# A change to a kernel

A Trainium2 kernel in raw Bass. Each change is traced through the code before it is run; then its result is given, and at the end why.

## The inputs

From the reference program:

~~~python
D_MODEL = 1024
BATCH = 1
SEQ = 512
DEPTH = 1
N_META = 16
BLOCK = 128
META_PAD = BLOCK - N_META
HEAD_DIM = 64
SB_HEADS = (D_MODEL // 2) // HEAD_DIM
RWKV_HEADS = (D_MODEL // 2) // HEAD_DIM
SB_WIDTH = SB_HEADS * HEAD_DIM
RWKV_WIDTH = RWKV_HEADS * HEAD_DIM
MIX_WIDTH = SB_WIDTH + RWKV_WIDTH
D_FF = 2816
W_LORA = 32
A_LORA = 32
G_LORA = 96
N_RWKV_COLS = 3 * RWKV_WIDTH + W_LORA + A_LORA + G_LORA
IN_COLS = 3 * SB_WIDTH + N_RWKV_COLS
RMS_EPS = 1e-6
LNX_EPS = 64e-5
GRID_W = 64
A_HEADS = 4
B_HEADS = 8
NA_ROWS_MAX = 8
NA_COLS = 16
C_HEADS = 8
C_KV_HEADS = 2
WINDOW = 128
T5_BUCKETS = 32
T5_MAX_DIST = 128
N_BRANCH = 3
BRANCH_W = 512
A_COLS = 3 * A_HEADS * 2 * HEAD_DIM
B_COLS = 3 * B_HEADS * HEAD_DIM
C_COLS = (C_HEADS + 2 * C_KV_HEADS) * HEAD_DIM
IN_COLS_2 = A_COLS + B_COLS + C_COLS
EPS = 1e-6
NEG = -1e30
_drawn_inputs = setup_inputs
def setup_inputs(seed=0):
    out = dict(first_inputs(seed))
    for name, value in second_inputs(seed + 1).items():
        if name != "x":
            out[name + "_2"] = value
    return out
def setup_inputs(seed=0):
    import zlib
    import numpy as np
    out = dict(_drawn_inputs(seed))
    spreads = {}
    factors = {'ffn1_norm': 4.651,
     'mix_norm': 2.909,
     'rwkv_w_up': 3.522,
     'rwkv_k_k': 20.167,
     'rwkv_k_a': 2.77,
     'rwkv_lnx_w': 21.291,
     'rwkv_lnx_b': 21.362,
     'ffn2_norm': 6.824,
     'lambda_q2_2': 4.614,
     'lambda_k2_2': 175.288,
     'subln_gain_2': 2.885,
     'sink_logits_2': 66.333,
     'norm_ffn2_2': 3.049}
    for name, (base, spread) in spreads.items():
        noise = np.random.default_rng([zlib.crc32(name.encode()), seed]).standard_normal(out[name].shape)
        drawn = base * np.exp(spread * noise) if base else spread * noise
        out[name] = __import__('jax').numpy.asarray(drawn.astype(out[name].dtype))
    for name, factor in factors.items():
        out[name] = (out[name] * factor).astype(out[name].dtype)
    return out
~~~

## The kernel

This version passes the check below. Parts that the changes do not touch are left out, as marked.

~~~python
import itertools
import math
from contextlib import ExitStack
import numpy as np
import concourse.bass as bass
from concourse import mybir
F32 = mybir.dt.float32
F32R = mybir.dt.float32r
ALU = mybir.AluOpType
ACT = mybir.ActivationFunctionType
AX = mybir.AxisListType
D = 1024
DT = D // 128
# ... lines 14 to 40 left out
NREL = L + SEQ - 1
# ... lines 42 to 45 left out
    at = 0
    for name, n in [("ffn1_norm", 8), ("mix_norm", 8), ("ffn2_norm", 8), ("final_norm", 8),
                    ("mu", 12), ("mu_wa", 1), ("mu_g", 1), ("w0", 4), ("a0", 4), ("k_k", 4),
                    ("k_a", 4), ("r_k", 4), ("lnx_w", 4), ("lnx_b", 4), ("norm_ffn1_2", 8),
                    ("norm_mix_2", 8), ("norm_ffn2_2", 8), ("final_norm_2", 8), ("subln", 1),
                    ("lq1", 1), ("lk1", 1), ("lq2", 1), ("lk2", 1)]:
        VECS[name] = at
        at += n
    return at
NVEC = _vec_columns()
LEVELS = [2, 4, 8, 16, 32]
CONSTS = {name: 128 * i for i, name in enumerate(
    ["ident", "ones", "pair_ones", "sb_mask", "head_of", "of_head_0", "of_head_1", "of_head_2", "of_head_3", "center"])}
C_CHUNK = 128 * len(CONSTS)
CHUNK = {name: C_CHUNK + 64 * i for i, name in enumerate(
    ["neg_strict", "incl", "strict", "incl_again", "first_t", "first_u", "ident", "ident_again"]
    + [f"level_{b}" for b in LEVELS])}
C_RESET = C_CHUNK + 64 * len(CHUNK)
NCONST = C_RESET + L
def shape_constants():
    c = np.zeros((128, NCONST), np.float32)
    p, f = np.arange(128)[:, None], np.arange(128)[None, :]
    def put(name, m):
        c[:, CONSTS[name]:CONSTS[name] + 128] = m
    put("ident", p == f)
    put("ones", 1)
    put("pair_ones", p // CH == f // CH)
    put("center", (p == f) - (p // CH == f // CH) / CH)
    put("head_of", f % 32 == 2 * (f // 32) + p // CH)
    for i in range(4):
        put(f"of_head_{i}", p % 32 == 2 * i + f // CH)
    put("sb_mask", np.where(f == 127, -NEG, np.where(f < p, 0.0, NEG)))
    def put_chunk(name, m):
        c[:, CHUNK[name]:CHUNK[name] + CH] = m
    s, t = p % CH, np.arange(CH)[None, :]
    put_chunk("neg_strict", np.where(s < t, -1.0, 0.0))
    put_chunk("strict", s < t)
    for name in ("incl", "incl_again"):
        put_chunk(name, s <= t)
    put_chunk("first_t", np.where((s // 2 == t // 2) & (s % 2 == 1) & (t % 2 == 0), -1.0, 0.0))
    put_chunk("first_u", np.where((s // 2 == t // 2) & (s % 2 == 0) & (t % 2 == 1), -1.0, 0.0))
    for name in ("ident", "ident_again"):
        put_chunk(name, s == t)
    for b in LEVELS:
        put_chunk(f"level_{b}", (s // (2 * b) == t // (2 * b)) & (s // b % 2 == 0) & (t // b % 2 == 1))
    reset = np.ones(L, np.float32)
    reset[0] = 0
    reset[NM::CH] = 0
    c[:, C_RESET:C_RESET + L] = reset
    return c
def bucket_onehot():
    rel = 511 - np.arange(NREL)
    n = np.abs(rel)
    nf = np.maximum(n, 1).astype(np.float32)
    large = 8 + (np.log(nf / np.float32(8)) / np.float32(math.log(16)) * np.float32(8)).astype(np.int32)
    bucket = np.where(rel > 0, 16, 0) + np.where(n < 8, n, np.minimum(large, 15))
    onehot = (np.arange(32)[:, None] == bucket[None]).astype(np.float32)
# ... lines 103 to 114 stand in the diff
    steps += [("part", 2, 0), ("p", last, 7), ("p", last, 3), ("p", last, 4), ("part", 2, 1)]
    return steps + [("down", 2, m) for m in range(DT)]
STEPS_OF_FFN = ffn_steps()
def ffn_ring(f):
    def downs(c):
        return [[("down", f, c, m)] for m in range(DT)]
    ring = [[("ab", f, 0)], [("c", f, 0), ("d", f, 0)], [("ab", f, 1)]]
    for n in range(FT - 1):
        ring += [[("e", f, n), ("c", f, n + 1)], [("g", f, n), ("d", f, n + 1)], [("f", f, n)]]
        if n + 1 in BEFORE_DOWN:
            ring += downs(BEFORE_DOWN[n + 1])
        if n + 2 < FT:
            ring.append([("ab", f, n + 2)])
    last = downs(2)
    return ring + [[("e", f, FT - 1), ("g", f, FT - 1)]] + last[:1] + [[("f", f, FT - 1)]] + last[1:]
def t3_made(f, i):
    return 1 if f == 0 else 4 * f - 3 + i + 1
class Weights:
    def __init__(self, dram):
        stages = [("ffn", 0), [(name, i) for name, i in PROJECTIONS], [("w_out", m) for m in range(DT)], ("ffn", 1), ("ffn", 2)]
        second = []
        for name, n in (("a_q", 4), ("a_k", 4), ("a_v", 4), ("b_q", 4), ("b_k", 4), ("b_v", 4),
                        ("c_q", 4), ("c_v", 1), ("c_k", 2)):
            second += [(name, i) for i in range(n)]
        gates = []
        for m in range(DT):
            for b in BRANCHES:
                gates += [("w_gate_2", b * DT + m), ("w_branch_2", b * DT + m)]
        stages += [second, gates + [("w_out_2", m) for m in range(DT)], ("ffn", 3)]
        self.done, ring, steps = {}, [], 0
        for stage in stages:
            if stage[0] == "ffn":
                f = stage[1]
                ring += ffn_ring(f)
                for kind, x, y in STEPS_OF_FFN:
                    if kind == "p" or kind == "down":
                        steps += 1
                        self.done[kind, f, x, y] = steps
            else:
                ring += [[unit] for unit in stage]
                for unit in stage:
                    steps += 1
                    self.done[unit] = steps
        self.items, self.at, self.half, self.freed = [], {}, [], []
        pairs, last = [], 0
        for held in ring:
            for x, item in enumerate(held):
                self.at[item] = len(self.items)
                self.items.append(item)
                value = 0
                if item[0] == "f":
                    self.half.append((NSPLIT, None))
                    value, last = last, self.done["p", item[1], item[2], 4]
                else:
                    self.half.append((len(pairs) % NSPLIT, x if len(held) == 2 else None))
# ... lines 170 to 172 left out
                self.freed.append(max(value, self.freed[-1] if self.freed else 0))
            if held[0][0] != "f":
                pairs.append(held)
        self.order_loads(dram)
    def ends_of(self, held):
        step = {"c": 5, "d": 6, "e": 7, "g": 3}
# ... lines 179 to 184 left out
    def order_loads(self, dram):
# ... lines 186 to 188 left out
        def load(key, view, slot, rank, until):
            filled[slot] += 1
            self.loads.append((key, view))
# ... lines 192 to 220 left out
SEMAPHORES = (
# ... lines 222 to 224 left out
    + ["w_hi", "w_lo", "w_used",
       "n_hi", "n_lo", "sq", "acc", "rsum", "root", "inv", "spread", "rt",
# ... lines 227 to 256 left out
    at = {}
    for i, (name, _) in enumerate(takes):
        at[name] = (i % slots, takes[i - slots][1] if i >= slots else ("load", 0))
    return at
def pairs_in_turn(takes, released, first=0):
    at = {}
    for i, (name, end) in enumerate(takes):
        pair = (first + i) % 4
        at[name] = (pair, (released[2 * pair], released[2 * pair + 1]))
# ... lines 266 to 291 left out
    for u, step in mixer_order(units, "PE"):
# ... lines 293 to 302 left out
    for u, step in mixer_order(units, "ACT"):
# ... lines 304 to 317 left out
    for u, step in mixer_order(units, "DVE"):
# ... lines 319 to 341 left out
def build(nc, dram, out):
    ctx = ExitStack()
    with ctx:
# ... lines 345 to 357 left out
        X, at = place("X", 0, DT, L)
        WR, at = place("WR", at, NR, SLOT)
        WH, at = place("WH", at, NSPLIT, SLOT, dtype=F32R)
        WL, at = place("WL", at, NSPLIT, SLOT, dtype=F32R)
        CST, at = place("CST", at, NCONST)
        VEC, at = place("VEC", at, NVEC)
        RT, at = place("RT", at, L)
        TMP, at = place("TMP", at, 4, L)
        SM, at = place("SM", at, 64)
        ENDS, at = place("ENDS", at, 4, 1 + SEQ // CH)
# ... lines 368 to 370 left out
        NHI, at = place("NHI", at, DT, L, dtype=F32R)
        NLO, at = place("NLO", at, DT, L, dtype=F32R)
# ... lines 373 to 375 left out
        OPH, at = place("OPH", AT_N, 6, 4, HALF, dtype=F32R)
        OPL, at = place("OPL", at, 6, 4, HALF, dtype=F32R)
        HH_A, at = place("HH_A", at, HS // 2, L, dtype=F32R)
        FILLER, _ = place("FILLER", at, 512)
        HL_A, at = place("HL_A", at, HS // 2, L, dtype=F32R)
        T4H, at = place("T4H", at, 4, HALF, dtype=F32R)
        WH_LAST, at = place("WH_LAST", at, 512, dtype=F32R)
        WL_LAST, at = place("WL_LAST", at, 512, dtype=F32R)
        assert at <= FREE + 16 * L + 5 * SEQ
        HH_B, at = place("HH_B", FREE + 16 * L + 5 * SEQ, HS // 2, L, dtype=F32R)
        HL_B, at = place("HL_B", at, HS // 2, L, dtype=F32R)
        TMPU, at = place("TMPU", at, 2, L)
        META, at = place("META", at, 2, DT, NM)
        FOLD, at = place("FOLD", at, 24)
        T14, at = place("T14", FREE + 22 * L + 10 * SEQ, 4, HALF)
        G12, at = place("G12", at, 2, HALF)
        T2F, at = place("T2F", at, 4, HALF)
        T3F, at = place("T3F", at, 4, HALF)
        WR_MORE, _ = place("WR_MORE", at - 8 * HALF, NX, SLOT)
        SUMS, at = place("SUMS", at, 4, 512)
        T4L, at = place("T4L", at, 4, HALF, dtype=F32R)
        NEGS, at = place("NEGS", at, 4, 8)
        assert at <= total_cols // 8 * 8 - 2 * L
        PS = ctx.enter_context(nc.psum_tensor("PS", [128, 8, 512], F32))
        bias_rows = nc.dram_tensor("bias_rows", [2, 12, NREL], F32).ap()
        KEEP = FREE + DT * L
        Y_S, at = place("Y_S", FREE - 192, 4, L)
        AT_KAPPA = at
        assert AT_KAPPA + 4 * LP == KEEP
        QK, at = place("QK", KEEP, 8, L)
# ... lines 406 to 412 left out
        WA, at = place("WA", AT_RKV + 12 * LP, L)
# ... lines 414 to 419 left out
        LORA, at = place("LORA", AT_END, 2, 512)
        KROOT, at = place("KROOT", at, HALF)
        assert at <= total_cols
        T_EVEN, at = place("T_EVEN", FREE, 3, L)
        assert at <= AT_KAPPA
        T_LAST, at = place("T_LAST", at_t, L)
        assert at <= AFTER_BONUS
        WORK = [(T_EVEN[:, 0, :], T_EVEN[:, 1, :], T_EVEN[:, 2, :]), (TMP[:, 2, :], TMP[:, 3, :], T_LAST)]
        KEEPS, at = place("KEEPS", AT_N, 4, 1344)
        PROD, at = place("PROD", at, 1344)
        assert at <= FREE - 192
        RENEW, at = place("RENEW", AT_END, 1344)
        assert at <= total_cols
        TURNED = [TMP.rearrange("p a n -> p (a n)")[:, 0:1792], AFTER]
        LORA_G, at = place("LORA_G", AT_END, 512)
        SMALL_1, at = place("SMALL_1", at, 768)
        assert at <= total_cols
        chunk_homes, chunk_turned = [], []
        flat_tmp = TMP.rearrange("p a n -> p (a n)")
        def chunk_home(s, at, small):
# ... lines 440 to 446 left out
            chunk_homes.append((NB, XC, TU, *rest))
            chunk_turned.append(BCV)
            return at
        at = chunk_home(0, AT_N, None)
        at = chunk_home(1, at, SMALL_1)
        at = chunk_home(2, at, flat_tmp[:, 0:768])
        assert at <= FREE - 192
        at = chunk_home(3, KEEP, flat_tmp[:, 768:1536])
        RS, SA = (flat_tmp[:, 1536 + 256 * i:1792 + 256 * i].rearrange("p (a n) -> p a n", a=4) for i in range(2))
        ST, at = place("ST", at, 2, 4, HD)
        STT, at = place("STT", at, 4, HD)
        BCV4, at = place("BCV4", at, 3, 4, HD)
        chunk_turned.append(BCV4)
        Y_R, _ = place("Y_R", AT_RKV - 4 * L, 4, L)
        assert at <= AT_RKV - 4 * L
        CEN, at = place("CEN", AFTER_BONUS, 4, L)
        HROOT, at = place("HROOT", at, 128)
# ... lines 464 to 466 left out
        QK2, at = place("QK2", FREE, 22, L)
        VA, at = place("VA", at, 5, 512)
        VB, at = place("VB", at, 5, 512)
        VC, AFTER_V = place("VC", at, 5, 128)
        ROWS, at = place("ROWS", AFTER_V, 2, NREL)
        HOT, at = place("HOT", at, NREL)
        TAB, at = place("TAB", at, 12)
        WIN, at = place("WIN", at, NREL)
        YL, at = place("YL", AFTER_V, 8, SEQ, dtype=F32R)
        VT, _ = place("VT", AFTER_V + 8 * SEQ - 64, 4, L)
        OA, at = place("OA", at, 16, 128)
        VMB, at = place("VMB", at, 6, 128)
        STAT, at = place("STAT", at, 6, 5, 2)
        NSINK, at = place("NSINK", at, NH)
        NORMS, at = place("NORMS", at, 4, 16)
        SQUARED, at = place("SQUARED", at, 128)
        assert at <= total_cols
        flat = TMP.rearrange("p a n -> p (a n)")
        VBO = flat[:, 0:1536].rearrange("p (a n) -> p a n", a=3)
        VCT = TMP[:, 3, :]
        YH, at = place("YH", FREE, 12, SEQ, dtype=F32R)
        MH, at = place("MH", at, DT, SEQ, dtype=F32R)
        ML_FIRST, _ = place("ML_FIRST", at, 2, SEQ, dtype=F32R)
        YL_C, at = place("YL_C", FREE + 22 * L, 4, SEQ, dtype=F32R)
        ML_REST, at = place("ML_REST", at, DT - 2, SEQ, dtype=F32R)
        ML = [ML_FIRST[:, m, :] if m < 2 else ML_REST[:, m - 2, :] for m in range(DT)]
        assert at <= AFTER_V - 640
        P, at = place("P", AT_N, 6, L)
        PT, at = place("PT", at, 2, 896)
        HANK, at = place("HANK", at, 2, 912)
        BIAS, at = place("BIAS", at, 3, 544)
# ... lines 498 to 503 left out
        def pcols(pair, R, lo=0, hi=128):
# ... lines 505 to 520 left out
        def heads_takes(root, sem):
            first = [(("head", sem, 0), (sem, 1)), (("root", root), ("rt", ROOTS[root]))]
# ... lines 523 to 530 left out
        def project_1_takes():
            takes = []
            for j in range(14):
                takes.append((("shift", j), ("sh_raw", j + 1)))
                if j == 0:
                    takes.append((("root", 1), ("rt", ROOTS[1])))
                if j in LORA_BEHIND:
                    takes += lora_takes(LORA_BEHIND.index(j))
                if j == NORMS_BEHIND:
                    takes.append((("ss",), ("kroot", 1)))
# ... lines 541 to 553 left out
        def ffn_banks(f, released):
            for kind, x, y in STEPS_OF_FFN:
# ... lines 556 to 559 left out
                if kind == "root":
                    s = FFN[f][5]
                    pair_of["root", s] = (2, (released[4], ("c12", FT * (f - 1) + FT - 1) if f == 2 else released[5]))
                    released[4] = released[5] = ("rt", ROOTS[s])
                if kind == "spread" and f == 2:
                    pair_of["root", 3] = (3, (released[6],))
                    released[6] = ("rt", ROOTS[3])
                if kind in ("part", "down") and ("down", f, x, y) not in pair_of:
                    pair = down_pair(f, x, y)
                    pair_of["down", f, x, y] = (pair, (released[2 * pair], released[2 * pair + 1]))
                    released[2 * pair] = released[2 * pair + 1] = ("d_t", 24 * f + 8 * x + y + 1)
        released = {bank: ("load", 0) for bank in range(8)}
        ffn_banks(0, released)
        pair_of.update(pairs_in_turn(project_1_takes(), released, 1))
        released = {bank: ("load", 0) for bank in range(8)}
        for m in range(PARTED):
            released[(5, 7, 1)[m]] = ("w_added", m + 1)
        for m, pair in zip(range(PARTED, DT), (0, 1, 2, 3, 1)):
            pair_of["w_out", m] = (pair, (released[2 * pair],))
            released[2 * pair] = ("w_added", m + 1)
        ffn_banks(1, released)
        ffn_banks(2, released)
        takes = heads_takes(5, "qk2") + value_takes("a_v", 5, "v_out2")
        takes += [(("brow", x), ("rowc", 3)) for x in range(2)]
        takes += [(("head", "qk2", i), qk2_made(i)) for i in range(8, 21)]
        takes += [(("b_t", x), ("v_out2", 13)) for x in range(4)]
        takes += [(("head", "qk2", i), qk2_made(i)) for i in range(21, C_LAST)]
        takes += [(("c_t",), ("v_out2", 15)), (("lam",), ("lam", 3)), (("head", "qk2", C_LAST), qk2_made(C_LAST))]
        pair_of.update(pairs_in_turn(takes, released, 0))
        takes = []
        for i in range(3 * DT):
            takes += [(("g_gate", i), ("g_scaled", i + 1)), (("g_branch", i), ("g_prod", i + 1))]
        takes += [(("w_out_2", m), ("w_added", DT + m + 1)) for m in range(DT)]
        released = {bank: ("load", 0) for bank in range(8)}
        pair_of.update(pairs_in_turn(takes, released, 0))
        ffn_banks(3, released)
        pair_of.update(pairs_in_turn([(("root", 7), ("rt", ROOTS[7]))], released, 3))
        def wait_all(q, events):
            for name, value in events:
                q.wait_ge(name, value)
        ACC_BASE = {1: 0, 2: 7, 5: 16, 6: 23, 7: 26}
        def acc_after(s, k):
            return 10 + 2 * (k - 1) + s - 2 if s in (3, 4) else ACC_BASE[s] + k
        tmp_of, tmp_end, tmp_next = {}, {x: ("load", 0) for x in range(4)}, [0]
        def tmp_in_turn(takes):
            for name, end in takes:
                x = tmp_next[0] % 4
                tmp_next[0] += 1
                tmp_of[name], tmp_end[x] = (x, tmp_end[x]), end
        def tmp_of_ffn(f):
            for m in range(FT):
                tmp_of["h", f, m], tmp_end[m % 4] = (m % 4, tmp_end[m % 4]), ("h_lo", FT // 2 * f + m // 2 + 1)
        def square_tmp(s):
            return [(("sq", s, k), ("acc", ACC_BASE[s] + k)) for k in range(1, DT)]
        rsq_at = {}
        def square_tmp_ffn(f):
            s = FFN[f][5]
            for k in range(1, DT):
                for x, t in ((1, 4), (0, 3)) if f == 2 else ((0, s),):
                    if k in ADDED_BY_POOL[f]:
                        end = ("acc", acc_after(t, k))
                    elif k == DT - 1:
                        end = ("rsum", 5 if f == 2 else s + 1)
                    else:
                        rsq_at[t, k] = len(rsq_at) + 1
                        end = ("rsq", rsq_at[t, k])
                    slot = {0: k % 4, 1: (0, 2, 3, 2, 0, 1, 2, 3)[k], 2: 2 * (k % 2) + x, 3: (0, 2, 3, 2, 0, 1, 2, 3)[k]}[f]
                    tmp_of["sq", t, k], tmp_end[slot] = (slot, tmp_end[slot]), end
        square_tmp_ffn(0)
        tmp_of_ffn(0)
        tmp_in_turn(square_tmp(1) + [(("shift", i), ("sh_mix", i + 1)) for i in range(14)])
        square_tmp_ffn(1)
        tmp_of_ffn(1)
        square_tmp_ffn(2)
        tmp_of_ffn(2)
        takes = square_tmp(5) + [(("kept", x), ("a_val", 48)) for x in range(4)]
        for m in range(DT):
            takes += [(("g", m, 0), ("g_sum", 2 * m + 1)), (("g", m, 1), ("g_sum", 2 * m + 2)),
                      (("g", m, 2), ("m_lo", m + 1))]
        tmp_in_turn(takes)
        square_tmp_ffn(3)
        tmp_of_ffn(3)
        tmp_in_turn(square_tmp(7))
        tmp_of.update({("shift", j): (j % 2, ("sh_mix", j - 1) if j > 1 else ("acc", ACC_BASE[2])) for j in range(14)})
        heads_2 = ([("a_q", i) for i in range(4)] + [("a_k", i) for i in range(4)] + [("b_q", i) for i in range(4)]
                   + [("b_k", i) for i in range(4)] + [("b_v", i) for i in range(4)] + [("c_q", i) for i in range(4)] + [("c_v", 0)] + [("c_k", i) for i in range(2)])
        heads_1 = [(name, i) for i in range(4) for name in ("in_q", "in_k")]
        units = mixer_units()
        count = mixer_counts(units)
        heads_of = [u for u in units if u[0] in ("a", "b", "c")]
        place_of = {u: k for k, u in enumerate(heads_of)}
        def ahead(u, n):
            k = place_of[u] - n
            return heads_of[k] if k >= 0 else None
        def backwards(slot, first, dims):
            at = HANK[:, slot, first:first + 1]
            return bass.AP(tensor=at.tensor, offset=at.offset,
                           ap=[list(at.ap[0])] + [[-step, n] for step, n in dims])
        def split_unit(i):
            slot, half = W.half[i]
            if slot == NSPLIT:
                return WH_LAST, WL_LAST
            cols = slice(0, SLOT) if half is None else slice(512 * half, 512 * half + 512)
            return WH[:, slot, cols], WL[:, slot, cols]
        def raw_slot(slot):
            return WR[:, slot, :] if slot < NR else WR_MORE[:, slot - NR, :]
        def raw_blocks(f, n):
            slot = W.slot["raw", f, n, 0]
            at = WR[:, slot:slot + 2, :] if slot < NR else WR_MORE
            return at.rearrange("p a (b n) -> p (a b) n", n=512)
        def wait_raw(q, key):
            q.wait_ge("w_in%d" % W.slot[key], W.loaded[key])
        def pe_product(e, q, pair_name, parts, halves, R, done, ready=None, order=None):
            pair, free = pair_of[pair_name]
            wait_all(q, free)
            kt, total = 0, sum(n for _, n in parts)
# ... lines 676 to 695 left out
        def pe_root(e, q, s, R):
            pair, free = pair_of["root", s]
# ... lines 698 to 703 left out
        def pe_spread(e, q, s, R):
            pair, _ = pair_of["root", s]
            q.wait_ge("inv", s + 1)
            q.wait_ge(*pair_of["root", s][1][0])
# ... lines 708 to 712 left out
        def act_root(e, q, s, R):
            pair, _ = pair_of["root", s]
# ... lines 715 to 717 left out
            e.activation(RCOL[:, first:5], PS[:, 2 * pair + 1, HALF + first:HALF + 5], ACT.Sqrt, bias=EPSV[:, 0:1],
                         scale=1.0 / D).then_inc(S["root"], 1)
        def act_spread(e, q, s, R):
            pair, _ = pair_of["root", s]
# ... lines 722 to 725 left out
        def dve_root(e, q, s, R):
            first = tiles_in(R)[0][0]
            q.wait_ge("root", s + 1)
            e.reciprocal(RCOL[:, first:5], RCOL[:, first:5]).then_inc(S["inv"], 1)
# ... lines 730 to 742 left out
        def act_split(e, q, i):
            if i < len(W.items):
                src = split_source(q, i)
                w = src.shape[1]
                q.wait_ge("w_used", W.freed[i])
                e.activation(split_unit(i)[0][:, 0:w], src, ACT.Copy).then_inc(S["w_hi"], 1)
        def dve_split(e, q, i):
            if i < len(W.items):
# ... lines 751 to 754 left out
                src = split_source(q, i)
                w = src.shape[1]
                hi, lo = split_unit(i)
                q.wait_ge("w_hi", i + 1)
                e.tensor_tensor(lo[:, 0:w], src, hi[:, 0:w].bitcast(F32), ALU.subtract).then_inc(S["w_lo"], 1)
# ... lines 760 to 788 left out
        def act_square(e, q, s, k, R):
# ... lines 790 to 792 left out
            else:
                slot, free = tmp_of["sq", s, k]
                q.wait_ge(*free)
                e.activation(tcols(TMP[:, slot, :], R), tcols(X[:, k, :], R), ACT.Square).then_inc(S["sq"], 1)
        def pool_squares(e, q, s, R, end=DT):
            for k in range(1, end):
# ... lines 799 to 801 left out
                e.tensor_tensor(tcols(ACC, R), tcols(ACC, R), tcols(TMP[:, slot, :], R),
# ... lines 803 to 924 left out
        def dve_late_operands(e, q, f, part):
            w = wide(FFN[f][0])
            if part == 0 and f:
                dve_third(e, q, f, 3)
                dve_third_low(e, q, f, 2)
            elif part == 0:
                for i in range(4):
                    dve_third(e, q, f, i)
            if part == 1 and f:
                dve_third_low(e, q, f, 3)
            elif part == 1:
                q.wait_ge("t3_hi", 1)
                e.tensor_tensor(OPL[:, 5, :, 0:w], T3F[:, :, 0:w], OPH[:, 5, :, 0:w].bitcast(F32),
                                ALU.subtract).then_inc(S["t3_lo"], 1)
            if part == 2:
                q.wait_ge("t4_hi", f + 1)
                e.tensor_tensor(T4L[:, :, 0:w], T14[:, :, 0:w], T4H[:, :, 0:w].bitcast(F32), ALU.subtract).then_inc(S["t4_lo"], 1)
        TWO_PAIR = pair_of["root", 4][0]
        NEW_SUMS = PS[:, 2 * TWO_PAIR + 1, HALF:HALF + 5]
        OLD_SUMS = PS[:, 2 * TWO_PAIR + 1, HALF + 8:HALF + 12]
        def act_to_meta(e, q, m):
            def squares():
                for s, dst, gain in ((3, ACC, 1.0), (4, ACC_2, vec("final_norm", m))):
                    if m > 0:
                        slot, free = tmp_of["sq", s, m]
                        q.wait_ge(*free)
                        dst = TMP[:, slot, :]
                    e.activation(dst[:, NM:L], X[:, m, NM:L], ACT.Square, scale=gain).then_inc(S["sq"], 1)
            act_operands(e, q, 2, m, squares)
            if m == 0:
                q.wait_ge("meta_gain", 1)
                for x in range(2):
                    e.activation(OPH[:, x, :, 0:NM], META[:, 0, 4 * x:4 * x + 4], ACT.Copy).then_inc(S["meta_hi"], 1)
                e.activation(META[:, 1], X[:, :, 0:NM], ACT.Square).then_inc(S["meta_sq"], 1)
        def dve_to_meta(e, q, m):
            if m == 0:
                q.wait_ge("small", 48)
                gains = VEC[:, VECS["norm_ffn1_2"]:VECS["norm_ffn1_2"] + DT].unsqueeze(2).broadcast_to([128, DT, NM])
                e.tensor_tensor(META[:, 0], X[:, :, 0:NM], gains, ALU.mult).then_inc(S["meta_gain"], 1)
                q.wait_ge("meta_gain", 1)
            dve_operands(e, q, 2, m)
            if m == 1:
                q.wait_ge("meta_hi", 2)
                for x in range(2):
                    e.tensor_tensor(OPL[:, x, :, 0:NM], META[:, 0, 4 * x:4 * x + 4], OPH[:, x, :, 0:NM].bitcast(F32),
                                    ALU.subtract).then_inc(S["meta_lo"], 1)
                q.wait_ge("meta_sq", 1)
                e.tensor_reduce(ACC_2[:, 0:NM], META[:, 1].rearrange("p k n -> p n k"), axis=AX.X,
                                op=ALU.add).then_inc(S["meta_acc"], 1)
        def pool_to_meta(e, q):
            for k in ADDED_BY_POOL[2]:
                for s, dst in ((3, ACC), (4, ACC_2)):
                    done = acc_after(s, k)
                    slot, _ = tmp_of["sq", s, k]
# ... lines 979 to 990 stand in the diff
                    data = ACC_2 if t == 4 else ACC
                else:
                    data = TMP[:, tmp_of["sq", t, k][0], :]
                    q.wait_ge("sq", 24 + 2 * k + t - 2 if f == 2 else DT * s + k + 1)
                for i, a, n in tiles_in(R):
                    last = e.matmul(at[:, i:i + 1], data[:, a:a + 128], cst("ones", 128, 1), start=opens, stop=k == DT - 1,
                                    skip_group_check=True)
                    opens = False
                if k == DT - 1:
                    last.then_inc(S["rsum"], 1)
                elif src is not None:
                    last.then_inc(S["rsq"], 1)
        def pe_sums_after(e, q, f, step):
            if f == 1 and step in (("down", 2, DT - 2), ("down", 2, DT - 1)):
                pe_square_sums(e, q, 2, TMP, step[2] - 2, opens=step[2] == DT - 2)
            if step == ("p", 0, 1):
                if f == 0:
                    q.wait_ge("sq", 1)
                    pe_square_sums(e, q, f, None, 0, opens=True)
                    for k in range(1, 3):
                        pe_square_sums(e, q, f, TMP, k)
# ... lines 1012 to 1028 stand in the diff
            e.tensor_scalar(W_EPS[:, 1:5], OLD_SUMS, EPS / D, EPS * EPS, ALU.mult, ALU.add).then_inc(S["two_w"], 1)
            q.wait_ge("two_w", 2)
            e.scalar_tensor_tensor(out=RCOL, in0=NEW_SUMS, scalar=1.0 / D, in1=W_EPS, op0=ALU.mult,
                                   op1=ALU.add).then_inc(S["folded"], 1)
        def dve_two_roots(e, q):
            q.wait_ge("root", 4)
            e.reciprocal(RCOL, RCOL).then_inc(S["inv"], 1)
            q.wait_ge("root", 5)
            e.reciprocal(RCOL_1, RCOL_1).then_inc(S["inv"], 1)
        def act_two_roots(e, q):
            q.wait_ge("folded", 1)
            e.activation(RCOL, RCOL, ACT.Sqrt).then_inc(S["root"], 1)
            e.activation(RCOL_1, OLD_SUMS, ACT.Sqrt, bias=EPSV[:, 0:1], scale=1.0 / D).then_inc(S["root"], 1)
        def pe_folded_spread(e, q):
            q.wait_ge("inv", 4)
            q.wait_ge("root", 5)
            q.wait_ge(*pair_of["root", 4][1][0])
            for i, a, n in tiles_in(FULL):
                o = PS[:, 2 * TWO_PAIR, a - NM:a - NM + n] if i else PS[:, 2 * TWO_PAIR + 1, 0:NM]
                last = e.matmul(o, RCOL[:, i:i + 1].broadcast_to([128, 128]), cst("ident", 128, n),
                                start=True, stop=True)
            last.then_inc(S["spread"], 1)
        def act_folded_spread(e, q):
            q.wait_ge("spread", 4)
            e.activation(RT[:, NM:L], PS[:, 2 * TWO_PAIR, 0:SEQ], ACT.Copy).then_inc(S["rt"], 1)
            e.activation(RT[:, 0:NM], PS[:, 2 * TWO_PAIR + 1, 0:NM], ACT.Copy).then_inc(S["rt"], 1)
        def pe_old_spread(e, q):
            pair, free = pair_of["root", 3]
            q.wait_ge("inv", 5)
            wait_all(q, free)
            for i, a, n in tiles_in(REAL):
                last = e.matmul(PS[:, 2 * pair, a - NM:a - NM + n], RCOL_1[:, i - 1:i].broadcast_to([128, 128]),
                                cst("ident", 128, n), start=True, stop=True)
            last.then_inc(S["spread"], 1)
        def act_old_spread(e, q):
            q.wait_ge("spread", 5)
            e.activation(ACC_2[:, NM:L], PS[:, 2 * pair_of["root", 3][0], 0:SEQ], ACT.Copy).then_inc(S["rt"], 1)
        def pe_filler(e, q, times):
            q.wait_ge("filled", 1)
            for _ in range(times):
                e.matmul(PS[:, 3, :], FILLER[:, 0:128], FILLER, start=True, stop=True, skip_group_check=True)
        def pe_step(e, q, f, n, s):
            R, ng = FFN[f][0], FFN[f][4]
            b, w = FT * f + n, wide(R)
            if s in (1, 2, 5):
                q.wait_ge(*bank_free[f, n, s])
            if s == 6:
                q.wait_ge("r1", b + 1)
            if s == 7:
                q.wait_ge("r2", b + 1)
            if s == 3:
                q.wait_ge("r5", b + 1)
            o = PS[:, du_bank(n, s), 0:w]
            if s == 4:
                q.wait_ge("c22", b + 1)
# ... lines 1084 to 1113 left out
        def tmp_pair(R, j):
            return TMP[:, 2 * j % 4:2 * j % 4 + 2, (0 if R is FULL else NM):L]
        def du_tile(n, x):
            return TMPU[:, x, :] if n % 2 else TMP[:, (n + x) % 4, :]
# ... lines 1118 to 1142 left out
        def pe_ffn(e, q, f):
            R, s = FFN[f][0], FFN[f][5]
            for kind, x, y in STEPS_OF_FFN:
# ... lines 1146 to 1150 left out
                elif kind == "spread":
# ... lines 1152 to 1165 left out
        def act_ffn(e, q, f, after):
# ... lines 1167 to 1169 left out
            for step in STEPS_OF_FFN:
# ... lines 1171 to 1189 left out
                if kind == "root" and f == 2:
                    act_two_roots(e, q)
                elif kind == "root":
# ... lines 1193 to 1196 left out
                elif kind == "spread":
# ... lines 1198 to 1218 left out
        def dve_first_tile(e, q, f, n):
            R, s, b, j = FFN[f][0], FFN[f][5], FT * f + n, n // 2
            t = tcols(TMP[:, 2 * j % 4, :], R)
            q.wait_ge("c11", b + 1)
            q.wait_ge("c12", b + 1)
            if n % 2 == 0:
                q.wait_ge("rt", ROOTS[s])
                e.tensor_tensor(t, t, tcols(RT, R), ALU.mult).then_inc(S["e0"], 1)
            else:
                q.wait_ge("silu", FT // 2 * f + j + 1)
                e.tensor_tensor(t, t, tcols(TMPU[:, 0, :], R), ALU.mult).then_inc(S["e0"], 1)
        def dve_second_tile(e, q, f, n):
            R, b, j = FFN[f][0], FT * f + n, n // 2
            t, u = TMP[:, (2 * j + 1) % 4, :], TMPU[:, 1, :]
            q.wait_ge("c22", b + 1)
            q.wait_ge("w_used", DONE["p", f, n, 4])
            for x in range(2):
                src = PS[:, du_bank(n, 4), 0:wide(R)] if x == 0 else half_of(u if n % 2 else t, R, 1)
                by = half_of(t if n % 2 else RT, R, x)
                e.scalar_tensor_tensor(out=half_of(t, R, x), in0=src, scalar=-1.0, in1=by, op0=ALU.mult,
                                       op1=ALU.mult).then_inc(S["e1"], 1)
        def down_tile(c, m):
            return (TMPU if c == 2 else T14.rearrange("p a n -> p (a n)").rearrange("p (a n) -> p a n", a=2))[:, m % 2, :]
        def dve_down(e, q, f, c, m):
            R, s = FFN[f][0], FFN[f][5]
            done, t = 24 * f + 8 * c + m + 1, down_tile(c, m)
            q.wait_ge("w_used", DONE["down", f, c, m])
            q.wait_ge("rt", ROOTS[s])
            e.tensor_tensor(tcols(t, R), pcols(pair_of["down", f, c, m][0], R), tcols(RT, R), ALU.mult).then_inc(S["d_t"], 1)
            if f == 2 and c == 0:
                q.wait_ge("rt", ROOTS[3])
                e.scalar_tensor_tensor(out=X[:, m, NM:L], in0=X[:, m, NM:L], scalar=vec("final_norm", m),
                                       in1=ACC_2[:, NM:L], op0=ALU.mult, op1=ALU.mult).then_inc(S["normed"], 1)
                q.wait_ge("normed", m + 1)
            q.wait_ge("d_t", done)
            e.scalar_tensor_tensor(out=tcols(X[:, m, :], R), in0=tcols(t, R), scalar=0.5, in1=tcols(X[:, m, :], R),
                                   op0=ALU.mult, op1=ALU.add).then_inc(S["added"], 1)
        def dve_ffn(e, q, f, after):
            R, s = FFN[f][0], FFN[f][5]
            w = wide(R)
            dve_split(e, q, U["ab", f, 1])
            dve_late_operands(e, q, f, 0)
            for step in STEPS_OF_FFN:
                kind, x, y = step
                b = FT * f + x
                if kind == "p" and y == 1:
                    if x == 0:
                        dve_sum(e, q, f, 0, 3)
                    for i in freed_by(f, step):
                        dve_split(e, q, i)
                    if x == 0:
                        dve_late_operands(e, q, f, 1)
                if kind == "p" and y == 2:
                    t = half_of(du_tile(x, 0), R, 0)
                    q.wait_ge("r1", b + 1)
                    q.wait_ge("w_used", DONE["p", f, x, 2])
                    e.tensor_tensor(t, t, PS[:, du_bank(x, 2), 0:w], ALU.add).then_inc(S["c11"], 1)
                    for i in freed_by(f, step):
                        dve_split(e, q, i)
                if kind == "p" and y == 7:
                    if x >= 2 and x % 2 == 0:
                        dve_low_hidden(e, q, f, x - 1)
                    freed = freed_by(f, step)
                    for i in freed:
                        dve_split(e, q, i)
                    t = half_of(du_tile(x, 1), R, 1)
                    q.wait_ge("r5", b + 1)
                    q.wait_ge("w_used", DONE["p", f, x, 7])
                    e.tensor_tensor(t, t, PS[:, du_bank(x, 7), 0:w], ALU.add).then_inc(S["c22"], 1)
                    if x + 2 < FT and U["e", f, x + 1] in freed:
                        dve_sum(e, q, f, x + 2, 1)
                if kind == "p" and y == 3:
                    t = half_of(du_tile(x, 0), R, 1)
                    q.wait_ge("r2", b + 1)
                    q.wait_ge("w_used", DONE["p", f, x, 3])
                    e.tensor_tensor(t, t, PS[:, du_bank(x, 3), 0:w], ALU.add).then_inc(S["c12"], 1)
                    if x + 1 < FT:
                        for i in freed_by(f, ("p", x + 1, 5)):
                            dve_split(e, q, i)
                    dve_first_tile(e, q, f, x)
                    for i in freed_by(f, step):
                        dve_split(e, q, i)
                if kind == "p" and y == 6:
                    if x == 0:
                        dve_late_operands(e, q, f, 2)
                        if f == 2:
                            dve_two_roots(e, q)
                        else:
                            dve_root(e, q, s, R)
                    for i in freed_by(f, step):
                        dve_split(e, q, i)
                if kind == "p" and y == 4:
                    dve_second_tile(e, q, f, x)
                    for i in freed_by(f, step):
                        dve_split(e, q, i)
                if kind == "root" and f == 2:
                    dve_folded_sums(e, q)
                if kind == "part" and y == 1:
                    dve_low_hidden(e, q, f, FT - 1)
                if kind == "down" and f == 3 and x == 2 and y == DT - 1:
                    dve_end(e, q)
                elif kind == "down":
                    dve_down(e, q, f, x, y)
                    for i in freed_by(f, step):
                        dve_split(e, q, i)
                    if x == 2:
                        after(y)
        def end_half(x):
            return slice(NM + 256 * x, NM + 256 * x + 256)
        END_PAIR, LAST_PAIR = pair_of["root", 7][0], pair_of["down", 3, 2, DT - 1][0]
        LAST_SQUARES = TMP[:, tmp_of["sq", 7, DT - 1][0], :]
        def end_sums(x):
            return PS[:, 2 * END_PAIR + 1, 2 * x:2 * x + 2]
        def pe_end_sums(e, q, x):
            for src in (ACC, LAST_SQUARES):
                for t in range(2):
                    a = NM + 256 * x + 128 * t
                    last = e.matmul(end_sums(x)[:, t:t + 1], src[:, a:a + 128], cst("ones", 128, 1),
                                    start=src is ACC and t == 0, stop=src is not ACC, skip_group_check=True)
                q.wait_ge("sq", DT * 7 + DT + x)
            last.then_inc(S["rsum"], 1)
        def pe_end_spread(e, q, x):
            q.wait_ge("inv", 8 + x)
            for t in range(2):
                last = e.matmul(PS[:, 2 * END_PAIR, 256 * x + 128 * t:256 * x + 128 * t + 128],
                                RCOL[:, 2 * x + t:2 * x + t + 1].broadcast_to([128, 128]), cst("ident"), start=True, stop=True)
            last.then_inc(S["spread"], 1)
        def pe_end(e, q):
            _, free = pair_of["down", 3, 2, DT - 1]
            wait_all(q, free)
            first, end = CHUNKS[2]
            i = U["down", 3, 2, DT - 1]
            q.wait_ge("w_lo", i + 1)
            wh, wl = split_unit(i)
            for x in range(2):
                for t in range(first, end):
                    if x == 1 and t == first + 2:
                        q.wait_ge("acc", ACC_BASE[7] + 6)
                        wait_all(q, pair_of["root", 7][1])
                        pe_end_sums(e, q, 0)
                    if x == 1 and t == first + 6:
                        pe_end_spread(e, q, 0)
                    cols = slice(128 * (t - first), 128 * (t - first) + 128)
                    hi, lo = (h[:, end_half(x)] for h in h_tile(t))
                    o = PS[:, 2 * LAST_PAIR + x, 0:256]
                    e.matmul(o, wh[:, cols], hi, start=t == first, stop=False)
                    e.matmul(o, wh[:, cols], lo, start=False, stop=False)
# ... lines 1366 to 1369 left out
        def act_end(e, q):
            q.wait_ge(*tmp_of["sq", 7, DT - 1][1])
            for x in range(2):
# ... lines 1373 to 1375 left out
                e.activation(RCOL[:, 2 * x:2 * x + 2], end_sums(x), ACT.Sqrt, bias=EPSV[:, 0:1],
                             scale=1.0 / D).then_inc(S["root"], 1)
        def dve_end(e, q):
            q.wait_ge("normed", DT)
            for x in range(2):
# ... lines 1381 to 1386 left out
                q.wait_ge("root", 8 + x)
# ... lines 1388 to 1498 left out
        def dve_project_1(e, q):
            for j, name in enumerate(SHIFTED):
                if j != 1:
                    dve_split(e, q, U[name] + 2)
                if j == 0:
                    dve_root(e, q, 1, FULL)
# ... lines 1505 to 1566 left out
        def dve_shift(e, q, j, unit):
# ... lines 1568 to 1583 left out
            e.tensor_tensor(TMP[0:rows, slot, :], RAW[0:rows, r, 0:L], RAW[0:rows, r, 1:L + 1],
                            ALU.subtract).then_inc(S["sh_diff"], 1)
            q.wait_ge("sh_diff", j + 1)
            e.scalar_tensor_tensor(out=dst, in0=TMP[0:rows, slot, :], scalar=mu, in1=RAW[0:rows, r, 1:L + 1],
# ... lines 1588 to 1799 left out
        for c, k in mixed_order:
            if k == 0:
                chunk_takes += [(("nb", c), ("nb", c + 1)), (("xc", c), ("xc", c + 1))]
            if k == 1:
                tus += 1
                tu_at[c, 0] = tus
                two_takes.append((("tus", c), ("t1", c + 1)))
# ... lines 1807 to 1809 left out
            if k == 2:
                chunk_takes.append((("xv", c), ("vh", c + 1)))
            if 3 <= k < 13 and k % 2 == 1:
                pm_at[c, (k - 3) // 2] = len(pm_at) + 1
                chunk_takes.append((("half", c, (k - 3) // 2), ("pm", len(pm_at))))
            if 3 <= k < 13 and k % 2 == 0:
                tus += 1
                tu_at[c, (k - 2) // 2] = tus
                two_takes.append((("corner", c, (k - 4) // 2), ("tu", tus)))
            if k == 12 and 2 <= c < 6:
                chunk_takes.append((("bs", c - 2), ("bonus", c - 1)))
            if k == 13:
                chunk_takes.append((("ks", c), ("rs", c + 1)))
            if k == 14:
                chunk_takes.append((("solve", c), ("sa", c + 1)))
# ... lines 1825 to 1837 left out
        def pe_rwkv(e, q):
# ... lines 1839 to 1845 left out
            for c, k in mixed_order:
# ... lines 1847 to 1859 left out
                if k == 1:
# ... lines 1861 to 1870 left out
                    if c == 0:
                        for g, parts in enumerate(((BETA, CHI), (VV,))):
                            bank, free = chunk_bank["first", g]
                            q.wait_ge(*free)
                            for w, src in enumerate(parts):
                                for p in range(4):
                                    at = 256 * w + 64 * p
                                    last = e.matmul(PS[HD:128, bank, at:at + 64], src[HD:128, p, tok],
# ... lines 1879 to 1882 left out
                    for g, src in enumerate((BETA, CHI, VV)):
                        bank, free = chunk_bank["tr", c, g]
                        q.wait_ge(*free)
                        for p in range(4):
                            last = e.transpose(PS[0:width, bank, 128 * p:128 * p + 128],
                                               src[:, p, CH * c:CH * c + width], cst("ident"))
# ... lines 1889 to 2077 left out
        def pe_head_norm(e, q):
# ... lines 2079 to 2083 left out
            for c in range(4):
                q.wait_ge("csq", c + 1)
                for a in range(4):
                    last = e.matmul(PS[32 * a:32 * a + 32, SUM_BANK, 0:128], cst("head_of")[:, 32 * c:32 * c + 32],
                                    TMP[:, c, NM + 128 * a:NM + 128 * a + 128], start=c == 0, stop=c == 3)
# ... lines 2089 to 2112 left out
        def act_head_norm(e, q):
            act_split(e, q, U["w_out", 2])
            q.wait_ge("state", 9)
            for c in range(4):
                q.wait_ge("m1", c + 1)
                e.activation(TMP[:, c, NM:L], PS[:, CEN_BANK[c], :], ACT.Square).then_inc(S["csq"], 1)
# ... lines 2119 to 2276 left out
        def dve_project_2(e, q):
# ... lines 2278 to 2280 left out
            for i, name in enumerate(heads_2):
                if i != 1:
                    dve_split(e, q, U[name] + 2)
                if i == 0:
                    dve_root(e, q, 5, FULL)
# ... lines 2286 to 2289 left out
                elif i == C_V:
# ... lines 2291 to 2598 left out
        def sync_strip(e, q, kind, h):
# ... lines 2600 to 2607 left out
            for row, head, first, dims, at, n in pieces:
                src = bass.AP(tensor=bias_rows.tensor, offset=(row * 12 + head) * NREL + first, ap=[[1, 128]] + dims)
# ... lines 2610 to 2612 left out
                e.dma_start(dst, src).then_inc(S["hank%d" % (s % 2)], 16)
# ... lines 2614 to 2651 left out
        def act_gates(e, q):
# ... lines 2653 to 2657 left out
            for m in range(DT):
                for j, b in enumerate(BRANCHES):
                    t, (slot, _) = 3 * m + j, tmp_of["g", m, j]
                    tt = TMP[:, slot, 0:SEQ]
# ... lines 2662 to 2671 left out
        def dve_gates(e, q):
# ... lines 2673 to 2680 left out
            for m in range(DT):
                for j, b in enumerate(BRANCHES):
                    t, (slot, free) = 3 * m + j, tmp_of["g", m, j]
                    tt = TMP[:, slot, 0:SEQ]
# ... lines 2685 to 2709 left out
                    if j > 0:
                        q.wait_ge("g_prod", t + 1)
                        q.wait_ge("g_sum", 2 * m + j - 1)
                        e.tensor_tensor(tt, tt, TMP[:, tmp_of["g", m, j - 1][0], 0:SEQ], ALU.add).then_inc(S["g_sum"], 1)
# ... lines 2714 to 2886 left out
    for n, at in (("a", 0), ("b", 1536)):
# ... lines 2888 to 2902 left out
        at = 8 * (first - SEEN[g])
# ... lines 2904 to 2917 left out
~~~

## The check

Each version is built for the chip and then run in the instruction-level simulator with its race detector on. The run must end, and the outputs must be finite and agree with the reference within bounds. A version can fail by a data race, a semaphore race, a deadlock, NaN or inf, wrong values, a read of memory that it has not written, or a refusal by the build. The simulator fills memory that was never written with NaN and refuses most reads of bytes that still belong to an earlier tile.

## Change 1, to the kernel above

~~~diff
--- before.py
+++ after.py
@@ -103,12 +103,15 @@
     window = np.where(n <= WINDOW, 0.0, NEG).astype(np.float32)
     return onehot, np.tile(window[None], (12, 1))
 def ffn_steps():
-    steps = [("p", 0, 1), ("p", 0, 5), ("p", 0, 2), ("root", 0, 0), ("p", 0, 6)]
+    steps = [("p", 0, 1), ("p", 0, 5), ("p", 0, 2), ("p", 0, 6)]
     for n in range(1, FT):
-        steps += [("p", n, 1), ("p", n, 2), ("p", n - 1, 7)]
+        steps += [("p", n, 1), ("p", n, 2)]
+        if n == 1:
+            steps.append(("root", 0, 0))
+        steps += [("p", n - 1, 7), ("p", n, 5)]
         if n == 1:
             steps.append(("spread", 0, 0))
-        steps += [("p", n, 5), ("p", n - 1, 3), ("p", n, 6), ("p", n - 1, 4)]
+        steps += [("p", n - 1, 3), ("p", n, 6), ("p", n - 1, 4)]
         if n in BEFORE_DOWN:
             steps += [("down", BEFORE_DOWN[n], m) for m in range(DT)]
     last = FT - 1
@@ -979,12 +982,12 @@
                     q.wait_ge("sq", 24 + 2 * k + s - 2)
                     q.wait_ge("acc", done - 2 if k > 1 else 0)
                     e.tensor_tensor(dst[:, NM:L], dst[:, NM:L], TMP[:, slot, NM:L], ALU.add).then_inc(S["acc"], 1)
-        def pe_square_sums(e, q, f, src, k, opens=False):
+        def pe_square_sums(e, q, f, src, k, opens=False, norms=(4, 3)):
             s = FFN[f][5]
             pair, free = pair_of["root", s]
             if opens:
                 q.wait_ge(*free[1])
-            for t in ((4, 3) if f == 2 else (s,)):
+            for t in (norms if f == 2 else (s,)):
                 R = FFN[f][0] if f != 2 or src is None and t == 4 else REAL
                 at = PS[:, 2 * pair + 1, HALF:HALF + 5] if t != 3 else PS[:, 2 * pair + 1, HALF + 7:HALF + 12]
                 if src is None:
@@ -1012,17 +1015,29 @@
                 elif f != 2:
                     q.wait_ge("acc", ACC_BASE[FFN[f][5]] + 3)
                     pe_square_sums(e, q, f, None, 0, opens=True)
-            if step == ("p", 0, 5):
-                if f == 2:
+            if f == 0 and step == ("p", 0, 5):
+                pe_square_sums(e, q, f, TMP, 3)
+                pe_square_sums(e, q, f, TMP, 4)
+            if f == 0 and step == ("p", 0, 2):
+                for k in range(5, DT):
+                    pe_square_sums(e, q, f, TMP, k)
+            if f in (1, 3):
+                for k, at in ((4, ("p", 0, 5)), (5, ("p", 0, 2)), (6, ("p", 0, 6)), (7, ("p", 1, 1))):
+                    if step == at:
+                        pe_square_sums(e, q, f, TMP, k)
+            if f == 2:
+                if step == ("p", 0, 5):
                     q.wait_ge("acc", acc_after(4, 3))
                     q.wait_ge("meta_acc", 1)
-                    pe_square_sums(e, q, f, None, 0)
-                if f == 0:
-                    pe_square_sums(e, q, f, TMP, 3)
-                pe_square_sums(e, q, f, TMP, 6 if f == 2 else 4)
-            if step == ("p", 0, 2):
-                for k in range(7 if f == 2 else 5, DT):
-                    pe_square_sums(e, q, f, TMP, k)
+                    pe_square_sums(e, q, f, None, 0, norms=(4,))
+                if step == ("p", 0, 2):
+                    pe_square_sums(e, q, f, None, 0, norms=(3,))
+                if step == ("p", 0, 6):
+                    pe_square_sums(e, q, f, TMP, 6)
+                if step == ("p", 1, 1):
+                    pe_square_sums(e, q, f, TMP, 7, norms=(4,))
+                if step == ("p", 1, 2):
+                    pe_square_sums(e, q, f, TMP, 7, norms=(3,))
         def dve_folded_sums(e, q):
             q.wait_ge("rsum", 5)
             e.tensor_copy(W_EPS[:, 0:1], EPSV[:, 0:1]).then_inc(S["two_w"], 1)
~~~

### Trace

1. The diff, hunk by hunk.
- `ffn_steps`: "root" moves from behind ("p",0,2) to behind ("p",1,2). "spread" moves from before ("p",1,5) to after it. This touches PSUM pair 2 (banks 4 and 5), pair 3 for the old norm, and `rsum`, `root`, `inv`, `spread`, `rt`.
- `pe_square_sums`: gains `norms=(4, 3)`, which is read only for f == 2.
- `pe_sums_after`: f 0 keeps k=3,4 behind p05 and k=5..7 behind p02. f 1 and 3 put k=4,5,6,7 behind p05, p02, p06, p11. f 2 puts k=0 norm 4 behind p05, k=0 norm 3 behind p02, k=6 behind p06, k=7 norm 4 behind p11 and k=7 norm 3 behind p12. This touches the TMP slots, `rsq`, `rsum`, and bank 5 columns from HALF on.

2. Weight accounting. `Weights` counts only "p" and "down" steps.
- Old p order: p01 p05 p02 p06 p11 p12 p07 p15 p03 p16 p04.
- New p order: p01 p05 p02 p06 p11 p12, root, p07 p15, spread, p03 p16 p04.
- For n=2 and n=21 the emitted list is p n 1, p n 2, p n-1 7, p n 5, p n-1 3, p n 6, p n-1 4, as before.

`self.done` is therefore identical, and so is `ffn_ring`.

3. Are the accumulation flags still sound? In f 2 the bank is opened by the k=4 sum at ("down",2,6) of f 1, since `opens=step[2] == DT - 2`. `opens=False` follows after the first matmul, so only one start clears the bits.
- Norm 4 uses columns HALF..HALF+4.
- Norm 3, with tiles 1..4, uses columns HALF+8..HALF+11.

Splitting the norms over steps leaves the columns disjoint and each sum complete. Nothing in the printed sum code opens the group twice.

4. Do the counters keep their order? `rsq_at` numbers t=4 before t=3 within each k. For k=6 the default `norms=(4, 3)` keeps that order. For k=7, norm 4 increments `rsum` at p11 and norm 3 at p12. `dve_folded_sums` waits `rsum` 5, and both k=7 squares name `("rsum", 5)` as their end. The root step now stands behind p12, so this chain is in order.

5. Moving a sum later keeps its TMP slot busy for longer. Which slots does n=0 need? `du_tile(n, x)` for even n is `TMP[:, (n + x) % 4, :]`, so n=0 uses slots 0 and 1. n=1 uses TMPU, and n=2 uses slots 2 and 3. `tmp_of["h", f, m]` takes slot m % 4 and carries `tmp_end[m % 4]` as the event that frees it.

6. f 1 and f 3 by that rule. The slot table is (0,2,3,2,0,1,2,3).
- k=4 in slot 0 is summed behind p05, before p06.
- k=5 in slot 1 is summed behind p02, also before p06.
- k=6 in slot 2 and k=7 in slot 3 move behind p06 and p11. Those slots are needed by n=2, whose first product comes after p04.

The later sums cost n=0 nothing here.

7. f 0 uses k % 4. k=4 in slot 0 is still summed behind p05 and k=5 in slot 1 behind p02. Those placements are unchanged from before.

8. f 2. The slot is `2 * (k % 2) + x`, looped over (x=1,t=4),(x=0,t=3). k=6 gives slot 1 for norm 4 and slot 0 for norm 3. k=7 gives slots 3 and 2. Is k=6 a PE sum rather than one added by Pool? PE reads `TMP, 6` in both versions, while the wait before k=0 is `acc_after(4, 3)`. Its end is therefore `("rsq", rsq_at[3, 6])`. k=6 is the last even k, so after `square_tmp_ffn(2)` `tmp_end[0]` is exactly that event, and `tmp_of_ffn(2)` gives it to `("h", 2, 0)`.

9. Who writes slot 0 for n=0? `dve_ffn` at y == 2 takes `t = half_of(du_tile(x, 0), R, 0)`, waits `r1` b+1 and adds into t. So the event `r1` marks the drain of p01 into TMP slot 0. The ACT lines that make `r1` are left out, but the slot's bookkeeping makes that write wait for rsq(3,6).

10. Who waits for `r1`? `pe_step`: `if s == 6: q.wait_ge("r1", b + 1)`. For f 2, n 0 that is `r1` 45 with FT = 22.
- Old PE order: p01, p05, then k=0 and the k=6 sums, p02, k=7, p06. rsq(3,6) came before the wait.
- New PE order: p01, p05, k=0 norm 4, p02, k=0 norm 3, p06, and only then `pe_square_sums(e, q, f, TMP, 6)`, because `pe_sums_after` runs behind its step.

PE stops at p06 on `r1` 45. ACT cannot give `r1` 45 until rsq(3,6), and that increment stands behind p06 on PE's in-order queue. This is a closed cycle.

11. Could another increment of `rsq` fill in? The count is cumulative, and only PE's sums increment it, one per (t,k). (3,6) is the last number in f 2, after (4,6). The increments up to that point come from earlier k, so the awaited value cannot be met early. If the hidden ACT write had no such wait, it would instead overwrite slot 0 while the late sum still has to read it. The table `("h", f, m)` exists for that wait.

12. The remaining place is p15 before spread. `ffn_banks` sets `released[4]` and `released[5]` to `("rt", ROOTS[s])` at root, and in f 2 takes bank 6 at spread. `du_bank` and the lines that update `released` for "p" are left out. If p15 used bank 4 or 5, PE would wait there on an `rt` that needs the later spread. That stays open and is not counted as a finding.

13. Weighing. The weight order, start flags, rsum chain and f 0, 1 and 3 close. The f 2 placement of k=6 behind p06 forms a cycle on every schedule: p06 → r1 → rsq(3,6) → after p06. What remains uncertain is the hidden ACT wait and the exact call position of `pe_sums_after`. The forecast is a hang in the third FFN, with a race on TMP slot 0 as the weaker alternative.

Verdict before the run: it deadlocks (chance of passing: 9 in 100).

### Result

The version deadlocked.

~~~text
DeadlockException: Deadlock detected!
simulate(): machine quiescent with 7 timeline(s) still parked — deadlock:
  Core 0: ACT waits for PE, PE waits for ACT.
  Core 0: ACT is stuck at I-3245 (EventSemaphore, just before kernel.py:1196): s_rsq (Sem120) is 13 and must be >= 15. PE I-15656 (Matmult, kernel.py:999) would add 1, but comes 16 instructions after I-15636, where PE is stuck; 4 more instructions would add to it.
  Core 0: PE is stuck at I-15636 (EventSemaphore, just before kernel.py:1117): s_r1 (Sem122) is 44 and must be >= 45. ACT I-3246 (Activation, kernel.py:1196) would add 1, but comes 1 instruction after I-3245, where ACT is stuck; 43 more instructions would add to it.
  Core 0: DVE is stuck at I-28336 (TensorTensor, kernel.py:762): s_w_hi (Sem145) is 350 and must be >= 351. ACT I-3247 (Activation, kernel.py:751) would add 1, but comes 2 instructions after I-3245, where ACT is stuck; 394 more instructions would add to it.
  Core 0: SP is stuck at I-494 (EventSemaphore, just before kernel.py:2734): s_t3_lo (Sem117) is 8 and must be >= 9. DVE I-28338 (TensorTensor, kernel.py:926) would add 1, but comes 1 instruction after I-28336, where DVE is stuck; 4 more instructions would add to it.
  Core 0: PL is stuck at I-1217 (EventSemaphore, just before kernel.py:805): s_sq (Sem150) is 40 and must be >= 42. ACT I-3811 (Activation, kernel.py:795) would add 1, but comes 332 instructions after I-3245, where ACT is stuck; 24 more instructions would add to it.
~~~

## Trying a fix

Step 10: ACT's `s_rsq` 15 is (3,6), PE's `s_r1` 45 is the p06 wait. Moving k=6 behind p02 breaks this cycle. The same slip stands in `dve_ffn`: `dve_two_roots` at p06 now precedes `dve_folded_sums` on DVE, yet needs its `folded` through ACT, so it must follow.

~~~diff
--- before.py
+++ after.py
@@ -1033,5 +1033,4 @@
                 if step == ("p", 0, 2):
                     pe_square_sums(e, q, f, None, 0, norms=(3,))
-                if step == ("p", 0, 6):
                     pe_square_sums(e, q, f, TMP, 6)
                 if step == ("p", 1, 1):
@@ -1317,7 +1316,5 @@
                     if x == 0:
                         dve_late_operands(e, q, f, 2)
-                        if f == 2:
-                            dve_two_roots(e, q)
-                        else:
+                        if f != 2:
                             dve_root(e, q, s, R)
                     for i in freed_by(f, step):
@@ -1329,4 +1326,5 @@
                 if kind == "root" and f == 2:
                     dve_folded_sums(e, q)
+                    dve_two_roots(e, q)
                 if kind == "part" and y == 1:
                     dve_low_hidden(e, q, f, FT - 1)
~~~

PE had already passed p02, and `sq` stood at 40, above the 38 that k=6 needs, so `rsq` reaches 15 and `r1` 45 follows. On DVE the folded sums now come before the reciprocals, behind p12 and `rsum` 5, with ACT's roots between them. The remaining risk is bank 6: if p15 holds it, the old spread waits on a later product. Left-out ACT ordering is a smaller risk; passing is likely. Chance of passing: 80 in 100.

The patched version passed the check.

The run confirms the pair of mends in the simulator; the patched version was not run on a chip. Moving k=6 cures the first cycle, and its sums still run later than before the change, though ahead of p06 again. No run tested the `dve_two_roots` move alone; the code alone shows its need. On DVE the splits at p06 now come before the reciprocals. Behind p05 was another place for k=6. The bank 6 risk was a guess at left-out lines, and p15 itself stands ahead of the old spread on PE's queue.

## Why change 1 failed

A wait holds everything behind it on its in-order queue, so an increment must not stand behind a wait that needs it. PE waited at ("p",0,6) for `r1` 45, ACT waited ahead of that increment for `rsq` 15, and the k=6 sums that bring `rsq` to 15 stood behind PE's wait. Before the change the k=6 sums ran behind ("p",0,5), ahead of ("p",0,6), which kept PE clear of it.

The same rule gives the second fault, which the run did not reach: a wait must also not precede, on its own queue, the instruction that starts the chain it waits for, even when that chain passes through another engine. Before the change the root step came ahead of ("p",0,6), so DVE made the folded sums first.

A chip would hang too; the Trainium skill's "Debugging Trainium Hangs" lists unsatisfiable semaphore waits as a cause.

The trace in hindsight. The forecast was right, by the right cause: step 10 decided it, with steps 8 and 9 supplying slot 0 and the (3,6) event.

Step 4's "this chain is in order" holds between PE's `rsum` increments and the root step's place behind p12. It is false for the whole chain, through `dve_folded_sums` to the roots, and step 13 is false in counting the "rsum chain" as closed. `dve_two_roots` still stood at ("p",0,6) and waited for `root` 4, while `dve_folded_sums` came later on the same DVE queue. The trace missed that second deadlock; the patched version does not have it.

Steps 9 and 10 rested on a left-out ACT wait, which the message settles, as it settles the call position. Step 12's doubt about the PSUM bank that ("p",1,5) uses before spread is settled for the simulator: the patched version keeps that order and passes.

To carry over. When a slot-releasing sum or a root step moves later in a shared step list, check on each engine's queue that the increment does not stand behind a wait that depends on it, including calls left at their old step on the other engines.
